# A change to a kernel

A Trainium2 kernel in raw Bass. Each change is traced through the code before it is run; then its result is given, and at the end why.

## The inputs

From the reference program:

~~~python
D_MODEL = 1024
BATCH = 1
SEQ = 2048
DEPTH = 1
DEC_BATCH = 8
DEC_SEQ = 8
PAST_LEN = 16384
PAGE_SIZE = 128
MIX_WIDTH = D_MODEL
CONV_DIM = MIX_WIDTH // 2
CONV_GROUPS = 8
CONV_W = 3
HGRN_DIM = MIX_WIDTH - CONV_DIM
HGRN_HEAD_DIM = 128
HGRN_HEADS = HGRN_DIM // HGRN_HEAD_DIM
HGRN_CHUNK = 64
IN_PROJ_DIM = 3 * CONV_DIM + 4 * HGRN_DIM
N_GROUPS = 4
EXPERTS_PER_GROUP = 8
N_EXPERTS = N_GROUPS * EXPERTS_PER_GROUP
TOP_K = 2
D_EXPERT = D_MODEL // 4
MOE_BLOCK = 128
LN_EPS = 1e-5
RMS_EPS = 1e-6
DEEPNORM_ALPHA = (2 * DEPTH) ** 0.25
DEEPNORM_BETA = (8 * DEPTH) ** -0.25
kernel_name = "hymba_conv_hgrn2_hmoe_deepnorm_step"
_drawn_inputs = setup_inputs
def setup_inputs(seed: int = 0) -> dict:
    key = jax.random.key(seed)
    ks = jax.random.split(key, 20)
    f32 = jnp.float32
    nrm = lambda k, shape, s: jax.random.normal(k, shape, f32) * s
    return {
        "x_prompt": nrm(ks[0], (BATCH, SEQ, D_MODEL), 1.0),
        "x_sample": nrm(ks[1], (DEC_BATCH, DEC_SEQ, D_MODEL), 1.0),
        "state_conv": nrm(ks[2], (DEPTH, DEC_BATCH, CONV_W - 1, CONV_DIM), 1.0),
        "state_hgrn": nrm(ks[3], (DEPTH, DEC_BATCH, HGRN_HEADS, HGRN_HEAD_DIM, HGRN_HEAD_DIM), 0.5),
        "c_prompt": nrm(ks[4], (BATCH, D_MODEL), 1.0),
        "c_sample": nrm(ks[5], (DEC_BATCH, D_MODEL), 1.0),
        "hgrn_lb_logits": nrm(ks[6], (DEPTH, HGRN_DIM), 0.5),
        "w_mod": nrm(ks[7], (DEPTH, D_MODEL, 6 * D_MODEL), 0.5 * D_MODEL ** -0.5),
        "b_mod": nrm(ks[8], (DEPTH, 6 * D_MODEL), 0.02),
        "w_in": nrm(ks[9], (DEPTH, D_MODEL, IN_PROJ_DIM), D_MODEL ** -0.5),
        "conv_w": nrm(ks[10], (DEPTH, CONV_W, CONV_DIM), CONV_W ** -0.5),
        "gnorm_w": 1.0 + nrm(ks[11], (DEPTH, HGRN_HEAD_DIM), 0.02),
        "w_out": nrm(ks[12], (DEPTH, MIX_WIDTH, D_MODEL), DEEPNORM_BETA * MIX_WIDTH ** -0.5),
        "ln_g": 1.0 + nrm(ks[13], (DEPTH, 2, D_MODEL), 0.02),
        "ln_b": nrm(ks[14], (DEPTH, 2, D_MODEL), 0.02),
        "w_router_group": nrm(ks[15], (DEPTH, D_MODEL, N_GROUPS), D_MODEL ** -0.5),
        "w_router_expert": nrm(ks[16], (DEPTH, D_MODEL, N_EXPERTS), D_MODEL ** -0.5),
        "w_e_gate": nrm(ks[17], (DEPTH, N_EXPERTS, D_MODEL, D_EXPERT), D_MODEL ** -0.5),
        "w_e_up": nrm(ks[18], (DEPTH, N_EXPERTS, D_MODEL, D_EXPERT), D_MODEL ** -0.5),
        "w_e_down": nrm(ks[19], (DEPTH, N_EXPERTS, D_EXPERT, D_MODEL), DEEPNORM_BETA * D_EXPERT ** -0.5),
    }
def setup_inputs(seed=0):
    import zlib
    import numpy as np
    out = dict(_drawn_inputs(seed))
    spreads = {}
    factors = {'state_hgrn': 6.848, 'gnorm_w': 112.337, 'state_conv': 4.267}
    for name, (base, spread) in spreads.items():
        noise = np.random.default_rng([zlib.crc32(name.encode()), seed]).standard_normal(out[name].shape)
        drawn = base * np.exp(spread * noise) if base else spread * noise
        out[name] = __import__('jax').numpy.asarray(drawn.astype(out[name].dtype))
    for name, factor in factors.items():
        out[name] = (out[name] * factor).astype(out[name].dtype)
    return out
~~~

## The kernel

This version passes the check below. Parts that the changes do not touch are left out, as marked.

~~~python
from contextlib import ExitStack
import numpy as np
import concourse.bass as bass
from concourse import mybir
P = 128
D = 1024
KT = D // P
SEQ = 2048
DEC_B = 8
DEC_L = 8
NSAMP = DEC_B * DEC_L
NTOK = SEQ + NSAMP
# ... lines 13 to 16 left out
SP_TOK = SEQ // SEGS
# ... lines 18 to 21 left out
CH = 128
NCH = SP_TOK // CH
LEVELS = 7
SLEVELS = 3
XT = SP_TOK // P
NE = 32
NG = 4
EPG = NE // NG
DE = 256
TILES = SEQ // P + 1
CAP = (TILES) * P
RAW = 3
MC = 256
# ... lines 35 to 52 left out
OUTS = [((1, SEQ, D), "float32"), ((DEC_B, DEC_L, D), "float32"), ((1, 1, 2, CONV_DIM), "float32"),
# ... lines 54 to 58 left out
def row_bcast(row, parts):
    return row.partition_broadcast(parts)
def modulation_phase(nc, io, keep, scr):
    NROW = 1 + DEC_B
# ... lines 63 to 69 stand in the diff
        ps = lambda name, shape: ctx.enter_context(nc.psum_tensor(name, shape, F32))
        sem = lambda name: ctx.enter_context(nc.semaphore(name))
        c_rows = sb("c_rows", [NROW, D])
        c_sig = sb("c_sig", [NROW, D])
# ... lines 74 to 81 left out
        blk_idx = sb("blk_idx", [P, CH // 2], I32)
        part_idx = sb("part_idx", [P, 1], I32)
        part_blk = sb("part_blk", [P, LEVELS], I32)
        part_blkf = sb("part_blkf", [P, LEVELS])
        blk_f = sb("blk_f", [P, CH // 2])
# ... lines 87 to 97 left out
        with nc.Block() as block:
# ... lines 99 to 120 left out
                        act.dma_start(head_par[:, h, 5:6], io["gnorm_w"][0].rearrange("(p a) -> p a", a=1)).then_inc(small_in, 16)
                act.wait_ge(c_silud, 2)
                act.activation(lbt[:, 2, :], lbt[:, 1, :], ACT.Sigmoid)
                act.activation(lbt[:, 3, :], lbt[:, 1, :], ACT.Sigmoid, scale=-1.0).then_inc(c_sigd, 1)
# ... lines 125 to 153 stand in the diff
                                   base=DEC_L - 1, pattern=[[DEC_L, DEC_B]], channel_multiplier=-1).then_inc(idx_rdy, 1)
                for l in range(LEVELS):
                    h, nb = 1 << l, CH >> (l + 1)
                    if l:
                        pool.wait_ge(modT_ps, l + 1)
                    pool.iota(blk_idx[:, :].rearrange("p (b h) -> p b h", b=nb),
                              pattern=[[2, nb], [0, h]], base=0, channel_multiplier=0).then_inc(idx_rdy, 1)
            @block.tensor
            def _(pe):
                pe.wait_ge(ident_rdy, 1)
                pe.wait_ge(c_silud, 1)
                for k in range(KT):
                    last = pe.transpose(ps_t[:, k * NROW:(k + 1) * NROW], c_silu[:, k * P:(k + 1) * P], ident[0:NROW, 0:NROW])
                last.then_inc(cT_ps, 1)
                pe.wait_ge(conv_in, 16)
                for h in range(HEADS):
                    last = pe.transpose(ps_x[:, h * 16:(h + 1) * 16], conv_rows[:, h * P:(h + 1) * P], ident[0:16, 0:16])
# ... lines 171 to 216 left out
                    dve.tensor_scalar(keep["lmask"][:, l, :], blk_f[:, :], part_blkf[:, l:l + 1], None, ALU.is_equal)
# ... lines 218 to 248 left out
def mixer_phase(nc, io, keep, scr, outs):
    ident, modT, head_par = keep["ident"], keep["modT"], keep["head_par"]
    lmask, ident_i, A, A_s = keep["lmask"], keep["ident_i"], keep["A"], keep["A_s"]
    x_cols, w_raw, x_in, raw_in = (keep[n] for n in ("x_cols", "w_raw", "x_in", "raw_in"))
    state, conv_carry, conv_state_s, bmask = keep["state"], keep["conv_carry"], keep["conv_state_s"], keep["bmask"]
    TW = SP_TOK + NSAMP
    HW_ = TW // 2
# ... lines 256 to 259 left out
    with ExitStack() as ctx:
        sb = lambda name, shape, dt=F32: ctx.enter_context(nc.sbuf_tensor(name, shape, dt))
        ps = lambda name, shape: ctx.enter_context(nc.psum_tensor(name, shape, F32))
        sem = lambda name: ctx.enter_context(nc.semaphore(name))
        xs_rows = sb("xs_rows", [P, D])
        w_mod = sb("w_mod", [P, KT, MC])
        u_f = sb("u_f", [P, 2, SP_TOK])
        w_hi = sb("w_hi", [P, WS, KT, P], F32R)
        w_lo = sb("w_lo", [P, WS, KT, P], F32R)
# ... lines 269 to 276 stand in the diff
        gg = sb("gg", [P, TW])
        v_tok = sb("v_tok", [P, NCH, P])
        k_tok = sb("k_tok", [P, NCH, P])
        s_chain = sb("s_chain", [P, NCH + 1, P])
        o_tok = sb("o_tok", [P, NCH + 1, P])
        o_sq = sb("o_sq", [P, NCH + 1, P])
        o_ss = sb("o_ss", [P, NCH + 1])
        o_ms = sb("o_ms", [P, NCH + 1])
        o_r = sb("o_r", [P, NCH + 1])
        cvv = sb("cvv", [P, 2 + SP_TOK + DEC_B * (2 + DEC_L)])
        cy = sb("cy", [P, TW])
        y_rec = sb("y_rec", [P, TW])
        ub_hi = sb("ub_hi", [P, KT, TW], F32R)
        ub_lo = sb("ub_lo", [P, KT, TW], F32R)
# ... lines 291 to 293 left out
        vs_msk = sb("vs_msk", [NSAMP, DEC_B, P])
        vs_tok = sb("vs_tok", [NSAMP, P])
        ks_tok = sb("ks_tok", [NSAMP, P])
        qs_msk = sb("qs_msk", [P, DEC_B * (NSAMP + DEC_L)])
# ... lines 298 to 304 left out
        pa = [ps("pa0", [P, 512]), ps("pa1", [P, 512])]
# ... lines 306 to 310 left out
        pa_free = [sem("pa_free0"), sem("pa_free1")]
# ... lines 312 to 314 left out
        gates, q_lev, k_lev = sem("gates"), sem("q_lev"), sem("k_lev")
        hg = sem("hg_ps")
# ... lines 317 to 348 left out
        def wl_view(u, l):
            n = [width(u) >> i if i <= SLEVELS else SP_TOK >> i for i in range(LEVELS + 1)]
            at = sum(n[1:l])
            return wl0[:, 0:n[0]] if l == 0 else wl[:, at:at + n[l]]
        def decay(u, l, n):
# ... lines 354 to 359 stand in the diff
        def like(u, ap):
            return ap[:, :].rearrange("p (a n) -> p a n", a=2) if samples(u) else ap[:, 0:SP_TOK]
        def slot_use(n):
            return n // 2
# ... lines 364 to 369 left out
        with nc.Block() as block:
            @block.sync
            def _(sp):
# ... lines 373 to 380 left out
                def store_conv(u):
# ... lines 382 to 384 left out
                    if samples(u):
                        sp.dma_start(scr["y"][h, :, SEQ:NTOK], cy[:, SP_TOK:TW]).then_inc(yc_out, 16)
                def store_rec(u):
# ... lines 388 to 393 left out
                    if samples(u):
                        sp.dma_start(scr["y"][HEADS + h, :, SEQ:NTOK], y_rec[:, SP_TOK:TW]).then_inc(yr_out, 16)
                def load_mod(i):
                    at = 2 * D + i * MC
# ... lines 398 to 403 left out
                    sp.dma_start(mod_b[:, i % 2, :], row_bcast(io["b_mod"][0, at:at + MC], 1 + DEC_B)).then_inc(mod_in, 16)
# ... lines 405 to 413 left out
                for u in range(UNITS):
# ... lines 415 to 427 left out
                    if u == MOD_UNITS + 1:
                        sp.wait_ge(mod_out, 16 * MOD_N)
                        sp.dma_start(xs_rows[:, 0:KT * NSAMP], io["x_sample_t"]).then_inc(xs_in, 16)
# ... lines 431 to 460 left out
            def _(act):
# ... lines 462 to 478 left out
                def outputs_out(u):
                    if samples(u):
                        act.wait_ge(hg, hg_at[u, "OS"])
# ... lines 482 to 484 left out
                        act.wait_ge(hg, hg_at[u - 1, "OT"])
                        act.activation(o_sq[0:NSAMP, NCH, :], pa[0][0:NSAMP, 0:P], ACT.Square).then_inc(pa_free[0], 1)
                    act.wait_ge(hg, hg_at[u, "O"])
                    if u:
                        act.wait_ge(o_nrm, u)
                        act.wait_ge(hg, hg_at[u - 1, "OT"])
                    act.activation(o_tok[:, 0:NCH, :], po[:, :].rearrange("p (c v) -> p c v", c=NCH), ACT.Copy)
                    act.activation(o_sq[:, 0:NCH, :], po[:, :].rearrange("p (c v) -> p c v", c=NCH), ACT.Square).then_inc(po_free, 1)
# ... lines 493 to 504 left out
                for u in range(UNITS):
# ... lines 506 to 511 left out
                    if u:
                        act.wait_ge(q_lev, 9 * u)
                        act.wait_ge(k_lev, LEVELS * u)
                    act.activation(like(u, wl0), proj(u, 0), ACT.Sigmoid)
                    if u:
                        act.wait_ge(hg, hg_at[u - 1, "SA" if samples(u - 1) else "DS"])
                    act.activation(like(u, kl[:, 0, :]), proj(u, 0), ACT.Sigmoid, scale=-1.0).then_inc(pr_free[n % 2], 1)
# ... lines 519 to 521 left out
                    act.activation(like(u, q0), proj(u, 1), ACT.Sigmoid).then_inc(ev, 1)
# ... lines 523 to 531 left out
                    act.wait_ge(hg, hg_at[u, "VT"])
                    act.activation(v_tok[:, :, :], pt[:, :].rearrange("p (c v) -> p c v", c=NCH), ACT.Copy).then_inc(pt_free, 1)
# ... lines 534 to 541 left out
                    act.wait_ge(hg, hg_at[u, "KT"])
                    act.activation(k_tok[:, :, :], pt[:, :].rearrange("p (c v) -> p c v", c=NCH), ACT.Copy).then_inc(pt_free, 1)
# ... lines 544 to 550 left out
                    if samples(u):
                        act.wait_ge(hg, hg_at[u, "SA"])
# ... lines 553 to 563 left out
            def _(pool):
# ... lines 565 to 568 left out
                for u in range(UNITS):
                    if u:
                        root(u - 1)
                    for l in range(LEVELS):
                        n = width(u) if l < SLEVELS else SP_TOK
                        hh = 1 << l
                        pool.wait_ge(gates, 8 * u + (l + 1))
                        src, dst = blocks(kl[:, l, 0:n], hh), blocks(kl[:, l + 1, 0:n], hh)
# ... lines 577 to 583 left out
            def _(pe):
# ... lines 585 to 604 left out
                    last.then_inc(proj_done, 1)
                def pa_wait(u, step):
                    for b in range(2):
                        if (u, step) in pa_at[b]:
# ... lines 609 to 619 stand in the diff
                    pe.wait_ge(pt_free, 4 * u)
                    for c in range(NCH):
                        last = pe.transpose(pt[:, c * P:(c + 1) * P], vT[:, c * P:(c + 1) * P], ident[:, :])
# ... lines 623 to 639 stand in the diff
                        last = pe.transpose(pt[:, c * P:(c + 1) * P], kl[:, LEVELS, c * P:(c + 1) * P], ident[:, :])
                    last.then_inc(hg, 1)
                def mid_scores(u):
                    pe.wait_ge(q_lev, 9 * u + 7)
                    pa_wait(u, "L23")
                    level(2, pa[0], 0)
                    level(3, pa[0], 256).then_inc(hg, 1)
                    pa_wait(u, "L45")
                    level(4, pa[1], 0)
                    level(5, pa[1], 256).then_inc(hg, 1)
                def last_scores(u):
                    pe.wait_ge(q_lev, 9 * u + 9)
                    pa_wait(u, "L6")
                    level(6, pa[0], 0).then_inc(hg, 1)
# ... lines 654 to 656 left out
                    for c in range(NCH):
                        last = pe.matmul(pt[:, c * P:(c + 1) * P], k_tok[:, c, :], v_tok[:, c, :], start=True, stop=True)
                    last.then_inc(hg, 1)
                    if samples(u):
# ... lines 661 to 665 left out
                        pe.transpose(pa[1][0:NSAMP, 288:288 + P], kl[:, SLEVELS, SP_TOK:TW], ident[:, :]).then_inc(hg, 1)
                def outputs(u):
                    if samples(u):
# ... lines 669 to 678 left out
                        last.then_inc(hg, 1)
                        pa_wait(u, "DS1")
                        pe.matmul(pa[1][:, :], ks_tok[:, :], vs_msk[:, 4:8, :].rearrange("s b v -> s (b v)"), start=True, stop=True).then_inc(hg, 1)
# ... lines 682 to 688 left out
                    last.then_inc(hg, 1)
                    if samples(u):
                        pa_wait(u, "DS0")
                        pe.matmul(pa[0][:, :], ks_tok[:, :], vs_msk[:, 0:4, :].rearrange("s b v -> s (b v)"), start=True, stop=True).then_inc(hg, 1)
                def out_transposes(u):
# ... lines 694 to 697 left out
                    last.then_inc(hg, 1)
                    if samples(u):
                        pa_wait(u, "OST")
                        pe.transpose(pa[1][:, 0:NSAMP], o_sq[0:NSAMP, NCH, :], ident[0:NSAMP, 0:NSAMP]).then_inc(hg, 1)
# ... lines 702 to 750 left out
            def _(dve):
# ... lines 752 to 759 left out
                def convert_samples():
                    dve.wait_ge(xs_in, 16)
                    x3 = xs_rows[:, 0:KT * NSAMP].rearrange("p (kb t) -> p kb t", t=DEC_L)
                    u3 = u_f[:, 0, :].rearrange("p (kb t) -> p kb t", t=DEC_L)
                    m3 = samp_mod[:, :, :].rearrange("p k (b a) -> p (k b) a", a=1)
                    dve.tensor_copy(samp_mod[:, :, :], modT[:, :, 1:1 + DEC_B])
                    dve.drain()
                    dve.tensor_tensor(u3, x3, m3[:, KT * DEC_B:2 * KT * DEC_B, :].broadcast_to([P, KT * DEC_B, DEC_L]), ALU.mult)
                    dve.drain()
                    dve.tensor_tensor(u3, u3, m3[:, 0:KT * DEC_B, :].broadcast_to([P, KT * DEC_B, DEC_L]), ALU.add)
                    dve.drain()
                    us = u_f[:, 0, :].rearrange("p (k t) -> p k t", k=KT)
                    dve.tensor_copy(ub_hi[:, :, SP_TOK:TW], us)
                    dve.drain()
# ... lines 774 to 783 stand in the diff
                    dve.tensor_reduce(o_ss[:, 0:c], o_sq[:, 0:c, :], axis=AX.X, op=ALU.add)
                    dve.drain()
                    dve.tensor_scalar(o_ms[:, 0:c], o_ss[:, 0:c], 1.0 / P, RMS_EPS, ALU.mult, ALU.add)
                    dve.drain().then_inc(o_mean, 1)
                def scale_out(u):
                    c = NCH + 1 if samples(u) else NCH
                    dve.wait_ge(o_rs, u + 1)
                    dve.tensor_tensor(o_sq[:, 0:c, :], o_tok[:, 0:c, :],
                                      o_r[:, 0:c].rearrange("p (c a) -> p c a", a=1).broadcast_to([P, c, P]), ALU.mult)
                    dve.drain().then_inc(o_nrm, 1)
                def sample_state(u):
                    i = u - FIRST_S
                    fade = decay(u, SLEVELS, TW // DEC_L)
                    dve.wait_ge(hg, hg_at[u, "DS1"])
                    if i:
                        dve.wait_ge(s1_out, 16 * i)
                    for b in list(range(4, DEC_B)) + list(range(4)):
                        if b == 0:
                            dve.wait_ge(hg, hg_at[u, "DS0"])
                        at = SP_TOK // DEC_L + b
                        last = dve.scalar_tensor_tensor(s1[:, b, :], s0[:, b, :], fade[:, at:at + 1],
                                                        pa[b // 4][:, (b % 4) * P:(b % 4 + 1) * P], ALU.mult, ALU.add)
                        if b % 4 == 3:
                            last.then_inc(pa_free[b // 4], 1)
                    dve.drain().then_inc(s1_rdy, 1)
                def recurrent_out(u):
                    dve.wait_ge(hg, hg_at[u, "OT"])
# ... lines 811 to 813 left out
                    if samples(u):
                        dve.wait_ge(hg, hg_at[u, "OST"])
                        dve.tensor_tensor(y_rec[:, SP_TOK:TW], pa[1][:, 0:NSAMP], gg[:, SP_TOK:TW], ALU.mult).then_inc(pa_free[1], 1)
# ... lines 817 to 869 left out
                for u in range(UNITS):
# ... lines 871 to 881 left out
                    dve.tensor_scalar(kl[:, 0, 0:w], kl[:, 0, 0:w], par[:, 1:2], None, ALU.mult)
                    dve.drain().then_inc(gates, 1)
                    for l in range(LEVELS):
                        m = (w if l < SLEVELS else SP_TOK) >> l
                        src = decay(u, l, m).rearrange("p (b two) -> p b two", two=2)
                        dve.tensor_tensor(decay(u, l + 1, m // 2), src[:, :, 0], src[:, :, 1], ALU.mult)
# ... lines 888 to 894 left out
                    dve.scalar_tensor_tensor(like(u, q0), proj(u, 1), QSCALE, like(u, q0), ALU.mult, ALU.mult).then_inc(pr_free[(n + 1) % 2], 1)
                    dve.drain().then_inc(q_lev, 1)
                    dve.tensor_tensor(ql[:, 0, 0:w], q0[:, 0:w], wl0[:, 0:w], ALU.mult)
                    dve.drain().then_inc(q_lev, 1)
                    for l in range(LEVELS):
                        m = w if l < SLEVELS else SP_TOK
                        hh = 1 << l
                        src, dst = blocks(ql[:, l, 0:m], hh), blocks(ql[:, l + 1, 0:m], hh)
                        wsrc = decay(u, l, m // hh)
# ... lines 904 to 909 stand in the diff
                    if u == FIRST_S:
                        dve.wait_ge(proj_done, NT * FIRST_S)
                        dve.memset(qs_msk[:, :], 0.0)
                        dve.drain()
                    if samples(u):
                        dve.tensor_copy(qs_msk[:, :].rearrange("p (b t) -> p b t", b=DEC_B)[:, :, 0:DEC_L],
                                        ql[:, SLEVELS, SP_TOK:TW].rearrange("p (b t) -> p b t", b=DEC_B)).then_inc(smsk, 1)
# ... lines 917 to 921 left out
                        low_u(q + 1)
                    split_lo(n + 5)
                    if u == FIRST_S - 1:
                        convert_samples()
# ... lines 926 to 938 stand in the diff
                    place(2, pa[0], 0)
                    dve.drain()
                    place(3, pa[0], 256).then_inc(pa_free[0], 1)
                    dve.drain()
                    dve.wait_ge(hg, hg_at[u, "L45"])
                    place(4, pa[1], 0)
                    dve.drain()
                    place(5, pa[1], 256).then_inc(pa_free[1], 1)
                    split_lo(n + 7)
                    dve.drain()
                    dve.wait_ge(hg, hg_at[u, "L6"])
                    place(6, pa[0], 0).then_inc(pa_free[0], 1)
# ... lines 951 to 953 left out
                    dve.wait_ge(hg, hg_at[u, "DS"])
                    for c in range(NCH):
                        last = dve.scalar_tensor_tensor(s_chain[:, c + 1, :], s_chain[:, c, :], decay(u, LEVELS, NCH)[:, c:c + 1],
                                                        pt[:, c * P:(c + 1) * P], ALU.mult, ALU.add)
                        if c < NCH - 1:
# ... lines 959 to 962 left out
                    if samples(u):
                        dve.wait_ge(st_rdy, u - FIRST_S + 1)
                        dve.copy_predicated(A_s[:, :], ident_i[0:NSAMP, 0:NSAMP], pa[1][0:NSAMP, 0:NSAMP])
                        for l in range(SLEVELS):
                            hh, m = 1 << l, NSAMP // 2
# ... lines 968 to 971 left out
                        last.then_inc(pa_free[1], 1)
                        dve.drain().then_inc(a_rdy, 1)
                        dve.tensor_tensor(vs_msk[:, :, :], vs_tok[:, :].rearrange("s (a v) -> s a v", a=1).broadcast_to([NSAMP, DEC_B, P]),
                                          bmask[:, :].rearrange("s (b a) -> s b a", a=1).broadcast_to([NSAMP, DEC_B, P]), ALU.mult).then_inc(smsk, 1)
# ... lines 976 to 989 left out
def output_phase(nc, io, keep, scr):
    YR = 3
    ident, neg_half, R = keep["ident"], keep["neg_half"], keep["R"]
# ... lines 993 to 996 left out
    with ExitStack() as ctx:
        sb = lambda name, shape, dt=F32: ctx.enter_context(nc.sbuf_tensor(name, shape, dt))
        ps = lambda name, shape: ctx.enter_context(nc.psum_tensor(name, shape, F32))
        sem = lambda name: ctx.enter_context(nc.semaphore(name))
# ... lines 1001 to 1020 left out
        NLIST = (NE + 1) * CAP // P
        slot_i = wo_raw[:, 6, 0:NLIST].bitcast(I32)
        fill = wo_raw[:, 3:6, :].rearrange("p k d -> p (k d)")[:, 0:4 * NLIST].bitcast(I32).rearrange("p (s c) -> p s c", c=4)
# ... lines 1024 to 1046 left out
        with nc.Block() as block:
            @block.sync
            def _(sp):
# ... lines 1050 to 1080 left out
                for b in range(DEC_B):
                    sp.dma_start(mod_s[b * DEC_L:(b + 1) * DEC_L].rearrange("p v d -> p (v d)"),
                                 row_bcast(scr["mod"][b + 1, 0:3 * D], DEC_L)).then_inc(mod_s_in, 16)
# ... lines 1084 to 1144 left out
            def _(pool):
                pool.memset(u2[0:1, 1, :], 0.0)
                pool.memset(logits[:, LAST, :], 0.0)
                pool.iota(R["rows"][:, :, 0, 0], pattern=[[P, T]], base=0, channel_multiplier=1)
                pool.iota(R["rows"][:, :, 1, 0], pattern=[[P, T]], base=0, channel_multiplier=1)
                pool.iota(R["rows"][:, :, 0, 1], pattern=[[2 * P, T]], base=0, channel_multiplier=2)
                pool.iota(R["rows"][:, :, 1, 1], pattern=[[2 * P, T]], base=1, channel_multiplier=2)
                pool.memset(R["rows"][:, :, :, 3], 0)
                pool.iota(R["cj_g"][:, :], pattern=[[1, NG]], base=-NG, channel_multiplier=0, allow_small_or_imprecise_dtypes=True)
                pool.iota(R["cj_e"][:, :], pattern=[[1, NE]], base=-NE, channel_multiplier=0, allow_small_or_imprecise_dtypes=True)
# ... lines 1155 to 1160 stand in the diff
                pool.wait_ge(consts, 1)
                pool.dma_start(scr["u2"][NTOK:NTOK + 1, :], u2[0:1, 1, :]).then_inc(init_out, 16)
                pool.wait_ge(wo_l, KT)
                pool.iota(slot_i[:, :], pattern=[[1, NLIST]], base=0, channel_multiplier=NLIST)
                pool.iota(fill[:, :, 0], pattern=[[0, NLIST]], base=NTOK, channel_multiplier=0)
                pool.memset(fill[:, :, 2:4], 0)
# ... lines 1167 to 1185 left out
                for t in range(T):
                    tile(t)
                    if t == 1:
                        pool.wait_ge(fill_rdy, 1)
                        pool.dma_start(scr["list"].rearrange("(p s) c -> p (s c)", p=P), fill.rearrange("p s c -> p (s c)")).then_inc(list_out, 16)
# ... lines 1191 to 1307 left out
                dve.tensor_copy(R["base"][:, 0, :], R["ecap"][:, :])
# ... lines 1309 to 1333 left out
def load_gate_up(eng, io, keep, e, s):
    for c, (w, landed) in enumerate((("w_e_gate", "wg_in"), ("w_e_up", "wu_in"))):
        eng.dma_start(gate_up_w(keep["gu_raw"], s)[:, :, c, :],
                      io[w][0, bass.ds(e, 1)].rearrange("e (k p) f -> p (e k) f", p=P)).then_inc(keep[landed], 16)
# ... lines 1338 to 1347 left out
def load_down(eng, io, keep, e, s):
    eng.dma_start(keep["dn_w"][:, bass.ds(s, 1), :].rearrange("p a (k n) -> p (a k) n", k=DE // P),
                  io["w_e_down"][0, bass.ds(e, 1)].rearrange("e (k p) n -> p (e k) n", p=P)).then_inc(keep["wd_in"], 16)
def expert_phase(nc, io, keep, scr):
    R = keep["R"]
    T = TILES
    BATCH = ((12, 15), (15, T))
    ident, blk_tab, exp_tab = keep["ident"], keep["blk_tab"], keep["exp_tab"]
# ... lines 1356 to 1363 left out
    with ExitStack() as ctx:
        sb = lambda name, shape, dt=F32: ctx.enter_context(nc.sbuf_tensor(name, shape, dt))
        ps = lambda name, shape: ctx.enter_context(nc.psum_tensor(name, shape, F32))
        sem = lambda name: ctx.enter_context(nc.semaphore(name))
# ... lines 1368 to 1372 left out
        hh = sb("hh", [P, DE])
# ... lines 1374 to 1378 left out
        ecap, pidx, base = R["ecap"], R["pidx"], R["base"]
# ... lines 1380 to 1382 left out
        nb = sb("nb", [P, NE])
# ... lines 1384 to 1386 left out
        odd = sb("odd", [1, 1], I32)
# ... lines 1388 to 1396 left out
        py = ps("py", [P, 1024])
# ... lines 1398 to 1422 left out
        with nc.Block() as block:
            @block.sync
            def _(sp):
# ... lines 1426 to 1446 left out
                for b in range(DEC_B):
                    sp.dma_start(keep["gate_s"][b * DEC_L:(b + 1) * DEC_L, :],
                                 row_bcast(scr["mod"][b + 1, 3 * D:4 * D], DEC_L)).then_inc(g2_in, 16)
# ... lines 1450 to 1459 left out
            def _(pool):
                def place(buf, i):
                    return buf[:, bass.ds(i, 1), :].rearrange("p a c -> p (a c)")
                def fetch_ids(b, at_ring):
                    at = pool.value_load(blk_tab[0:1, bass.ds(P + b, 1)], min_val=0, max_val=(NE + 1) * (CAP // P) - 1)
                    pool.dma_start(place(ids_ring, at_ring), scr["list"][bass.ds(at * P, P), :]).then_inc(ids_in, 16)
                def gather(b, at_ring, half):
                    pool.tensor_copy(ids_now[:, :], place(ids_ring, at_ring)).then_inc(kept, 1)
                    wait_apart(pool, kept, b, tick)
                    pool.indirect_dma_start(xg[:, half, :], None, scr["u2"],
                                            bass.IndirectOffsetOnAxis(ap=ids_now[:, 0:1], axis=0)).then_inc(xg_in, 16)
# ... lines 1471 to 1474 left out
                pool.dma_start(ids_ring[:, 0, :], scr["list"][0:P, :]).then_inc(ids_in, 16)
                pool.wait_ge(ids_in, 16)
                pool.indirect_dma_start(xg[:, 0, :], None, scr["u2"],
                                        bass.IndirectOffsetOnAxis(ap=ids_ring[:, 0, 0:1], axis=0)).then_inc(xg_in, 16)
# ... lines 1479 to 1488 left out
                def block(g, half):
# ... lines 1490 to 1495 left out
                    pool.tensor_copy(ids_cur[:, half, :], place(ids_ring, g % RING)).then_inc(cur, 1)
# ... lines 1497 to 1500 left out
                    pool.indirect_dma_start(scr["y2"], bass.IndirectOffsetOnAxis(ap=ids_cur[:, half, 1:2], axis=0), y_sb[:, half, :], None).then_inc(y_out, 16)
# ... lines 1502 to 1510 left out
            def _(act):
# ... lines 1512 to 1518 left out
                def x_evac(b, half):
                    act.wait_ge(xT_ps, b + 1)
                    act.activation(x_hi[:, bass.ds(half, 1), :].rearrange("p a w -> p (a w)"), px[:, :], ACT.Copy).then_inc(x_h, 1)
# ... lines 1522 to 1524 left out
                def block_work(g, gu_next):
# ... lines 1526 to 1534 left out
                    act.activation(y_sb[:, bass.ds(now, 1), :].rearrange("p a d -> p (a d)"), py[:, :], ACT.Copy,
                                   scale=ids_cur[:, bass.ds(now, 1), 2:3].rearrange("p a c -> p (a c)").bitcast(F32)).then_inc(y_rdy, 1)
# ... lines 1537 to 1556 left out
            def _(dve):
                def split_gu(e, a, last=None):
                    split_low(dve, keep, e, a, dve.snap(e % 2), dve.snap(e % RAW))
                def x_evac(b, half):
                    dve.wait_ge(x_h, b + 1)
                    dve.tensor_tensor(x_lo[:, bass.ds(half, 1), :].rearrange("p a w -> p (a w)"), px[:, :],
                                      x_hi[:, bass.ds(half, 1), :].rearrange("p a w -> p (a w)").bitcast(F32), ALU.subtract).then_inc(x_l, 1)
                def gate(b, half):
# ... lines 1565 to 1567 left out
                    dve.tensor_tensor(hh[:, :], bank(half, DE, GU), gsil[:, :], ALU.mult).then_inc(h_rdy, 1)
# ... lines 1569 to 1592 left out
                src = 0
                step = 1
                while step < NE:
# ... lines 1596 to 1598 left out
                    src, step = 1 - src, step * 2
# ... lines 1600 to 1631 left out
            def _(pe):
# ... lines 1633 to 1671 left out
                def block_step(g, half):
# ... lines 1673 to 1681 left out
                    for k in range(KD):
                        for hf in range(2):
                            at = k * D + hf * 512
# ... lines 1685 to 1690 left out
def combine_phase(nc, io, keep, scr, outs):
    T = TILES
    LAST = T - 1
    R = 6
    with ExitStack() as ctx:
        sb = lambda name, shape, dt=F32: ctx.enter_context(nc.sbuf_tensor(name, shape, dt))
        ps = lambda name, shape: ctx.enter_context(nc.psum_tensor(name, shape, F32))
        sem = lambda name: ctx.enter_context(nc.semaphore(name))
# ... lines 1699 to 1849 left out
    R = {n: sb(n, [P, BT]) for n in ("gmax", "gsum", "psel", "gidx", "m1", "m2", "e1", "dm", "w1", "w2")}
# ... lines 1851 to 1855 left out
        "base": sb("base", [P, T + 1, NE]),
# ... lines 1857 to 1918 left out
def count_rows(pe, keep, rk, a, b, rk_rdy):
# ... lines 1920 to 1922 left out
    pe.matmul(rk[:, 256:256 + n], keep["ones"][:, :], mf, start=True, stop=True).then_inc(rk_rdy, 1)
# ... lines 1924 to 1931 left out
def place_rows(dve, R, rk, a, b, gs_rdy, w_rdy, rk_rdy, done, dest_rdy):
    t, n = slice(0, b - a), b - a
    base, posf, tmp = R["base"], R["posf"][:, t, :], R["tmp"][:, t, :]
# ... lines 1935 to 1959 left out
def scatter_rows(pool, R, scr, a, b, sc_out):
    for t in range(a, b):
        n = NSAMP if t == TILES - 1 else P
        for k in range(2):
            pool.indirect_dma_start(scr["list"], bass.IndirectOffsetOnAxis(ap=R["dest"][0:n, t, k:k + 1], axis=0),
                                    R["rows"][0:n, t, k, :], None).then_inc(sc_out, 16)
def build(nc, io, outs):
    scr = {
        "mod": nc.dram_tensor("mod_scratch", [1 + DEC_B, 4 * D], F32).ap(),
        "y": nc.dram_tensor("y_scratch", [2 * HEADS, P, NTOK], F32).ap(),
        "x1": nc.dram_tensor("x1_scratch", [NTOK, D], F32).ap(),
        "u2": nc.dram_tensor("u2_scratch", [NTOK + 1, D], F32).ap(),
        "list": nc.dram_tensor("list_scratch", [(NE + 1) * CAP, 4], I32).ap(),
        "y2": nc.dram_tensor("y2_scratch", [2 * NTOK + P, D], F32).ap(),
    }
    with ExitStack() as ctx:
# ... lines 1976 to 1985 stand in the diff
        }
        with ExitStack() as mctx:
            mb = lambda name, shape, dt=F32: mctx.enter_context(nc.sbuf_tensor(name, shape, dt))
            keep.update({
                "ident_i": mb("ident_i", [P, P], I32),
                "sel_q": mb("sel_q", [P, 1 + DEC_B]),
                "bmask": mb("bmask", [NSAMP, DEC_B]),
                "lmask": mb("lmask", [P, LEVELS, CH // 2], I32),
                "modT": mb("modT", [P, 2 * KT, 1 + DEC_B]),
                "head_par": mb("head_par", [P, HEADS, 6]),
                "A": mb("A", [P, NCH, CH]),
                "A_s": mb("A_s", [NSAMP, NSAMP]),
# ... lines 1998 to 2003 left out
                "raw_in": [mctx.enter_context(nc.semaphore("raw_in%d" % s)) for s in range(WRAW)],
            })
            modulation_phase(nc, io, keep, scr)
            mixer_phase(nc, io, keep, scr, outs)
# ... lines 2008 to 2013 stand in the diff
        keep.update({"gate_p": sb("gate_p", [P, D]), "gate_s": sb("gate_s", [NSAMP, D]), "ln2": sb("ln2", [P, 2, D])})
        with ExitStack() as ectx:
            for name, slots, width, dt in (("gu_raw", RAW, 2 * KT * DE, F32), ("gu_hi", 2, 2 * KT * DE, F32R),
                                           ("gu_lo", 2, 2 * KT * DE, F32R), ("dn_w", RAW, DE // P * D, F32)):
# ... lines 2018 to 2022 left out
def lay_out(inputs):
# ... lines 2024 to 2030 left out
    a["x_sample_t"] = a["x_sample"].reshape(NSAMP, KT, P).transpose(2, 1, 0).reshape(P, KT * NSAMP)
# ... lines 2032 to 2046 left out
~~~

## The check

Each version is built for the chip and then run in the instruction-level simulator with its race detector on. The run must end, and the outputs must be finite and agree with the reference within bounds. A version can fail by a data race, a semaphore race, a deadlock, NaN or inf, wrong values, a read of memory that it has not written, or a refusal by the build. The simulator fills memory that was never written with NaN and refuses most reads of bytes that still belong to an earlier tile. The race detector takes semaphore waits and drains, with what follows from them, as order. Queue order serves between TensorE's matmuls and transposes, except in the row-tile case below; on another engine it does not order a compute instruction's write after an earlier compute instruction's read, whatever the distance. It also counts as data races, when nothing orders them, two engines on one PSUM bank and 32-partition quadrant, reads included; two matmuls from different row tiles of one tiling mode into one bank and quadrant; and two Pool instructions in which different Q7 cores both read or both write the same 16 partitions, the cores being counted from each operand's start partition. A wait on an engine's compute instruction covers its earlier compute instructions. Most reads of SBUF or PSUM bytes last written under another tensor's name are refused, padding included.

## Change 1, to the kernel above

~~~diff
--- before.py
+++ after.py
@@ -63,7 +63,7 @@
     NT_CH = 2 * D // 512
     WR = 4
     Q = P // 32
-    ident, modT, sel_p, sel_s = keep["ident"], keep["modT"], keep["sel_p"], keep["sel_s"]
+    ident, modT = keep["ident"], keep["modT"]
     head_par = keep["head_par"]
     with ExitStack() as ctx:
         sb = lambda name, shape, dt=F32: ctx.enter_context(nc.sbuf_tensor(name, shape, dt))
@@ -125,29 +125,16 @@
             @block.gpsimd
             def _(pool):
                 pool.memset(ident[:, :], 0.0)
-                pool.memset(sel_p[:, :], 0.0)
-                pool.memset(sel_s[:, :], 1.0)
                 pool.drain()
                 pool.affine_select(out=ident[:, :], in_=ident[:, :], compare_op=ALU.not_equal, fill=1.0,
                                    base=0, pattern=[[-1, P]], channel_multiplier=1)
-                pool.affine_select(out=sel_p[:, :], in_=sel_p[:, :], compare_op=ALU.not_equal, fill=1.0,
-                                   base=0, pattern=[[0, P]], channel_multiplier=1)
-                pool.affine_select(out=sel_s[:, :], in_=sel_s[:, :], compare_op=ALU.is_ge, fill=0.0,
-                                   base=DEC_L, pattern=[[1, NSAMP]], channel_multiplier=-DEC_L)
-                pool.drain()
-                pool.affine_select(out=sel_s[:, :], in_=sel_s[:, :], compare_op=ALU.is_ge, fill=0.0,
-                                   base=-1, pattern=[[-1, NSAMP]], channel_multiplier=DEC_L)
                 pool.drain()
                 pool.tensor_copy(keep["ident_i"][:, :], ident[:, :]).then_inc(ident_rdy, 1)
                 pool.memset(keep["bmask"][:, :], 1.0)
                 pool.memset(keep["neg_half"][:, :], -0.5)
-                pool.memset(keep["ones"][:, :], 1.0)
-                pool.memset(keep["tri"][:, :], 1.0)
                 pool.drain()
                 pool.affine_select(out=keep["bmask"][:, :], in_=keep["bmask"][:, :], compare_op=ALU.is_ge, fill=0.0,
                                    base=0, pattern=[[-DEC_L, DEC_B]], channel_multiplier=1)
-                pool.affine_select(out=keep["tri"][:, :], in_=keep["tri"][:, :], compare_op=ALU.is_ge, fill=0.0,
-                                   base=-1, pattern=[[1, P]], channel_multiplier=-1)
                 pool.iota(part_idx[:, :], pattern=[[0, 1]], base=0, channel_multiplier=1)
                 pool.drain()
                 pool.affine_select(out=keep["bmask"][:, :], in_=keep["bmask"][:, :], compare_op=ALU.is_ge, fill=0.0,
@@ -269,8 +256,8 @@
         vT = sb("vT", [P, TW])
         cbs = sb("cbs", [P, TW])
         ccs = sb("ccs", [P, TW])
-        q0 = sb("q0", [P, TW])
-        ql = sb("ql", [P, LEVELS + 1, TW])
+        qq = sb("qq", [P, LEVELS + 3, TW])
+        q0, ql, q_odd = qq[:, 0, :], qq[:, 1:LEVELS + 2, :], qq[:, LEVELS + 2, :]
         kl = sb("kl", [P, LEVELS + 1, TW])
         wl0 = sb("wl0", [P, TW])
         wl = sb("wl", [P, TW])
@@ -354,6 +341,14 @@
             return wl_view(u, l)[:, 0:n]
         def blocks(ap, h):
             return ap.rearrange("p (b two h) -> p b two h", two=2, h=h)
+        def even_and_left(t0):
+            planes = qq[:, :, :].rearrange("p l t -> p (l t)")[:, t0:t0 + 2 * (TW + 1)].rearrange("p (a t) -> p a t", a=2)
+            return planes[:, :, 0:CH].rearrange("p a (b two) -> p a b two", two=2)[:, :, :, 0]
+        def pair_and_odd(t0):
+            at = blocks(ql[:, 1, t0:t0 + CH], 2)[:, :, 1, :]
+            return bass.AP(at.tensor, at.offset, [list(at.ap[0]), [q_odd.offset - ql[:, 1, :].offset, 2]] + [list(d) for d in at.ap[1:]])
+        def keys_of(l):
+            return CH - (1 << l)
         def proj(u, j):
             slot = pr[(NT * u + j) % 2]
             return slot[:, :].rearrange("p (a n) -> p a n", a=2)[:, :, 0:HW_] if samples(u) else slot[:, 0:SP_TOK]
@@ -609,11 +604,12 @@
                             pe.wait_ge(pa_free[b], pa_at[b][u, step])
                 def level(l, out, col, tok=P, nch=NCH, base=0):
                     hh = 1 << l
+                    keys = keys_of(l) if tok == CH else tok
                     for c in range(nch):
                         t0 = base + c * tok
                         right = blocks(ql[:, l, t0:t0 + tok], hh)[:, :, 1, :]
-                        last = pe.matmul(out[0:tok, col + c * tok // 2:col + (c + 1) * tok // 2],
-                                         kl[:, l, t0:t0 + tok], right, start=True, stop=True)
+                        last = pe.matmul(out[0:keys, col + c * tok // 2:col + (c + 1) * tok // 2],
+                                         kl[:, l, t0:t0 + keys], right, start=True, stop=True)
                     return last
                 def v_transposes(u):
                     pe.wait_ge(ev, 6 * u + 3)
@@ -623,17 +619,19 @@
                     last.then_inc(hg, 1)
                 def first_scores(u):
                     pe.wait_ge(gates, 8 * u + 1)
-                    pe.wait_ge(q_lev, 9 * u + 1)
+                    pe.wait_ge(q_lev, 9 * u + 2)
                     pa_wait(u, "DIAG")
                     for c in range(NCH):
                         last = pe.matmul(pa[0][:, c * P:(c + 1) * P], kl[:, 0, c * P:(c + 1) * P],
-                                         q0[:, c * P:(c + 1) * P], start=True, stop=True)
+                                         even_and_left(c * P), start=True, stop=True)
                     last.then_inc(hg, 1)
                     pe.wait_ge(q_lev, 9 * u + 3)
                     pe.wait_ge(k_lev, LEVELS * u + 1)
                     pa_wait(u, "L01")
-                    level(0, pa[1], 0)
-                    level(1, pa[1], 256).then_inc(hg, 1)
+                    for c in range(NCH):
+                        last = pe.matmul(pa[1][:, c * P:(c + 1) * P], kl[:, 1, c * P:(c + 1) * P],
+                                         pair_and_odd(c * P), start=True, stop=True)
+                    last.then_inc(hg, 1)
                     pe.wait_ge(k_lev, LEVELS * u + LEVELS)
                     pe.wait_ge(pt_free, 4 * u + 1)
                     for c in range(NCH):
@@ -774,10 +772,24 @@
                     dve.tensor_tensor(ub_lo[:, :, SP_TOK:TW], us, ub_hi[:, :, SP_TOK:TW].bitcast(F32), ALU.subtract).then_inc(u_rdy, 1)
                 def place(l, src, col):
                     hh = 1 << l
-                    nb = CH // (2 * hh)
-                    out = A[:, :, :].rearrange("p c (b two h) -> p c b two h", two=2, h=hh)[:, :, :, 1, :]
-                    mask = lmask[:, l, :].rearrange("p (a b h) -> p a b h", a=1, h=hh).broadcast_to([P, NCH, nb, hh])
-                    return dve.copy_predicated(out, mask, src[:, col:col + NCH * P // 2].rearrange("p (c b h) -> p c b h", c=NCH, h=hh))
+                    nb, k = CH // (2 * hh), keys_of(l)
+                    out = A[0:k, :, :].rearrange("p c (b two h) -> p c b two h", two=2, h=hh)[:, :, :, 1, :]
+                    mask = lmask[0:k, l, :].rearrange("p (a b h) -> p a b h", a=1, h=hh).broadcast_to([k, NCH, nb, hh])
+                    return dve.copy_predicated(out, mask, src[0:k, col:col + NCH * P // 2].rearrange("p (c b h) -> p c b h", c=NCH, h=hh))
+                def place_even_and_left():
+                    out = A[:, :, :].rearrange("p c (b two) -> p c two b", two=2)
+                    mask = ident_i[:, :].rearrange("p (a d b two) -> p a d b two", a=1, d=1, two=2)[:, :, :, :, 0]
+                    return dve.copy_predicated(out, mask.broadcast_to([P, NCH, 2, CH // 2]),
+                                               pa[0][:, :].rearrange("p (c two b) -> p c two b", c=NCH, two=2))
+                def place_pair():
+                    out = A[:, :, :].rearrange("p c (b two h) -> p c b two h", two=2, h=2)[:, :, :, 1, :]
+                    mask = lmask[:, 1, :].rearrange("p (a b h) -> p a b h", a=1, h=2).broadcast_to([P, NCH, CH // 4, 2])
+                    return dve.copy_predicated(out, mask, pa[1][:, :].rearrange("p (c two b h) -> p c two b h", c=NCH, two=2, h=2)[:, :, 0])
+                def place_odd():
+                    out = A[:, :, :].rearrange("p c (b two) -> p c b two", two=2)[:, :, :, 1]
+                    mask = ident_i[:, :].rearrange("p (a b two) -> p a b two", a=1, two=2)[:, :, :, 1]
+                    return dve.copy_predicated(out, mask.broadcast_to([P, NCH, CH // 2]),
+                                               pa[1][:, :].rearrange("p (c two b) -> p c two b", c=NCH, two=2)[:, :, 1])
                 def mean_square(u):
                     c = NCH + 1 if samples(u) else NCH
                     dve.wait_ge(o_evac, u + 1)
@@ -904,6 +916,9 @@
                         wleft = wsrc.rearrange("p (b two) -> p b two", two=2)[:, :, 0:1].broadcast_to([P, m // (2 * hh), hh])
                         dve.tensor_tensor(dst[:, :, 1, :], src[:, :, 1, :], wleft, ALU.mult)
                         dve.tensor_copy(dst[:, :, 0, :], src[:, :, 0, :])
+                        if l == 0:
+                            odd = q0[:, 0:SP_TOK].rearrange("p (b j two) -> p b j two", j=2, two=2)[:, :, :, 1]
+                            dve.tensor_copy(blocks(q_odd[:, 0:SP_TOK], 2)[:, :, 1, :], odd)
                         dve.drain().then_inc(q_lev, 1)
                         if l == 1 and u:
                             recurrent_out(u - 1)
@@ -926,13 +941,12 @@
                     dve.wait_ge(ev, 6 * u + 4)
                     dve.scalar_tensor_tensor(like(u, gg), proj(u, 3), par[:, 5:6], like(u, gg), ALU.mult, ALU.mult).then_inc(pr_free[(n + 3) % 2], 1)
                     dve.wait_ge(hg, hg_at[u, "DIAG"])
-                    dve.copy_predicated(A[:, :, :], ident_i[:, :].rearrange("p (a t) -> p a t", a=1).broadcast_to([P, NCH, P]),
-                                        pa[0][:, :].rearrange("p (c t) -> p c t", c=NCH)).then_inc(pa_free[0], 1)
+                    place_even_and_left().then_inc(pa_free[0], 1)
                     dve.drain()
                     dve.wait_ge(hg, hg_at[u, "L01"])
-                    place(0, pa[1], 0)
-                    dve.drain()
-                    place(1, pa[1], 256).then_inc(pa_free[1], 1)
+                    place_pair()
+                    dve.drain()
+                    place_odd().then_inc(pa_free[1], 1)
                     split_lo(n + 6)
                     dve.drain()
                     dve.wait_ge(hg, hg_at[u, "L23"])
@@ -1155,6 +1169,11 @@
                 pool.iota(R["ecap"][:, :], pattern=[[CAP, NE]], base=0, channel_multiplier=0, allow_small_or_imprecise_dtypes=True)
                 pool.iota(R["pidx"][:, :], pattern=[[0, 1]], base=0, channel_multiplier=1, allow_small_or_imprecise_dtypes=True)
                 pool.memset(R["valid"][:, :], 1.0)
+                pool.memset(keep["ones"][:, :], 1.0)
+                pool.memset(keep["tri"][:, :], 1.0)
+                pool.drain()
+                pool.affine_select(out=keep["tri"][:, :], in_=keep["tri"][:, :], compare_op=ALU.is_ge, fill=0.0,
+                                   base=-1, pattern=[[1, P]], channel_multiplier=-1)
                 pool.drain()
                 pool.memset(R["valid"][NSAMP:P, LAST:T], 0.0)
                 pool.drain().then_inc(consts, 1)
@@ -1976,10 +1995,6 @@
         sb = lambda name, shape, dt=F32: ctx.enter_context(nc.sbuf_tensor(name, shape, dt))
         keep = {
             "ident": sb("ident", [P, P]),
-            "ones": sb("ones", [P, P]),
-            "tri": sb("tri", [P, P]),
-            "sel_p": sb("sel_p", [1 + DEC_B, P]),
-            "sel_s": sb("sel_s", [1 + DEC_B, NSAMP]),
             "neg_half": sb("neg_half", [P, 8]),
             "cT": sb("cT", [P, KT, 32]),
             "tick": ctx.enter_context(nc.semaphore("tick")),
@@ -2008,6 +2023,8 @@
         keep.update({
             "blk_tab": sb("blk_tab", [1, 2 * P], I32),
             "exp_tab": sb("exp_tab", [1, NE + 1], I32),
+            "ones": sb("ones", [P, P]),
+            "tri": sb("tri", [P, P]),
             "R": routing_tiles(sb),
         })
         output_phase(nc, io, keep, scr)
~~~

### Trace

1. The hunks in order.
- Modulation unpack: drops `sel_p`, `sel_s`.
- Modulation Pool: drops the building of both and of `ones`, `tri`, with some drains.
- Mixer SBUF: `q0` and `ql` become planes of one `qq`, with a new plane `q_odd`.
- Helpers: `even_and_left`, `pair_and_odd`, `keys_of`.
- PE: `level` with fewer key columns, and new DIAG and L01 matmuls in `first_scores`.
- DVE placing: `place` on k partitions, plus three new placers.
- DVE level loop: one copy into `q_odd` at l = 0.
- DVE unit: calls the new placers.
- Output Pool: builds `ones`, `tri` before `consts`.
- Allocation: four names leave the early `keep`; `ones` and `tri` are allocated after `mctx`.

2. Modulation Pool. What remains is memset `ident`, drain, affine_select in place, drain, tensor_copy to `ident_i` with `ident_rdy`. Each dependent pair keeps a drain. For `bmask`: memset, drain, affine_select, iota of `part_idx`, drain, affine_select. No wait was removed. Whether an omitted line still names `sel_p` or `sel_s` cannot be seen; no printed line does.

3. Shapes of `qq`. `level(1,…,256)` puts NCH·64 = 256 columns after column 256, so NCH = 4, SP_TOK = 512, TW = 576. `qq` has 10 planes: 0 is `q0`, 1 to 8 are `ql[0..7]`, 9 is `q_odd`. The highest `ql` index, LEVELS = 7, is plane 8. Slicing such views, as in `q0[:, 0:w]` and `ql[:, l, …]`, stays inside the planes.

4. Space. The mixer gains one plane, 2304 B per partition. It loses `ones` and `tri` (512 each), `sel_p` (512) and `sel_s` (256), 1792 B in all. Growth is 512 B. The total cannot be formed because many allocations are left out. The output phase loses 768 B.

5. `even_and_left(t0)`. The slice has 2·577 = 1154 columns, split in rows of 577. Row 0 begins at plane 0, token t0; row 1 at t0+577, which is plane 1, token t0+1. Taking every second of 128 gives `q0` at even tokens, then `ql[0]` at odd tokens: 64 + 64 columns. For c = 3, t0 = 384 and the slice ends at 1538 of 5760. The steps are 577 and 2 fp32 elements along the row, with the partition only in dim 0, as the Trainium skill's SBUF page requires.

6. Is `ql[0]` ready at DIAG? The wait was raised to `q_lev, 9 * u + 2`. The first increment follows the drain after `q0`, the second the drain after `ql[:, 0, 0:w]`. Both planes are complete. DVE waits on nothing from DIAG before that second increment in the printed lines, so the higher wait makes no visible cycle.

7. `pair_and_odd(t0)`. `at` is `ql[1]` at tokens t0+4b+2+h, dims [4,32],[1,2]. The added dim steps plane 9 minus plane 2, 7·576 = 4032. Its last element at t0 = 384 is 1152 + 386 + 4032 + 124 + 1 = 5695, below 5760. It has three free dims and 128 moving columns.

8. Who writes `q_odd` there? At l = 0, `odd` is `q0` at 4b+2j+1, shape [P,128,2], copied to tokens 4b+2+j. For b = 0 it carries q0[1], q0[3] at 2, 3; for b = 127, q0[509], q0[511] at 510, 511. Exactly the slots read are written. `dve.drain().then_inc(q_lev, 1)` follows, and this is the third increment, for which L01 waits. The unwritten half of the plane is never addressed.

9. Do the odd diagonals come out right with `kl[1]`? Query scaling multiplies the right half by the left decay, so the keys must scale the left half and keep the right: `kl[1]` at odd tokens equals `kl[0]`. The Pool lines doing it are left out, but `ql`'s recurrence and the state update `s_chain * decay + k_tok·v` need that convention. Then `kl[1][odd]·q0[odd]` is the old diagonal. The wait for `k_lev` at 7u+1 is unchanged.

10. Placement. In DIAG, `ident_i[p, 2b]` selects p = 2b for both halves: A[2b, 2b] from column b and A[2b, 2b+1] from column 64+b. The old level 0 mask compared the key index with 2b, so the selected set is the same. `place_pair` takes half 0 as (b, h), shape [P,4,32,2], matching its mask. `place_odd` takes half 1 with `ident_i[p, 2b+1]`. All three shapes agree, the mask has zero steps only in broadcast dims, and there is one PSUM input each.

11. Ordering of these reads and A's writes. DIAG is followed by drain; `place_pair`, drain, `place_odd`, then `split_lo` and drain. `pa_free[1]` rides on `place_odd`, after the drain behind `place_pair`, so PE's L45 into that bank follows both reads. The increments in `hg` and `pa_free` are the same in number.

12. Could the next unit overwrite early? DVE rewrites `ql[0]` and `q_odd` after its own waits on DIAG and L01 of the earlier unit. ACT rewrites `q0` after `q_lev` 9u, which covers the new copy's read, and after `hg` at DS or SA of u−1, behind DIAG. Later `ql` planes are being written while L01 runs, but its pattern names only planes 2 and 9.

13. Reduced keys. At l = 2 to 6, keys = 124, 120, 112, 96, 64. The last right block of a chunk is never a left block, so dropped rows had zero masks. `place` reads `src[0:k]`, exactly the rows written. Samples pass tok 64 (NSAMP), not CH, and keep all keys. K stays 128, so no second row tile arises.

14. `ones` and `tri` in the output phase. Pool memsets them, drains, selects `tri` in place, drains, memsets `valid`, then drains into `consts`. The drain before the shifted-start `valid[NSAMP:P]` memset remains. Their printed reader, `count_rows` on PE, multiplies by a mask that rests on `cj_g`, `valid` and logits, whose Pool-written part is published by that same `consts`. The exact waits are left out. A PE wait on the DVE mask carries the order onward. No printed line in the first two phases reads either name.

15. The riskiest new access is L01's read of `q_odd` across planes, closed by the drain behind the copy and `pe.wait_ge(q_lev, 9 * u + 3)`. Residual doubts are the 512 B of growth and the unseen waits before `count_rows`. The forecast is a pass.

Verdict before the run: it passes the check (chance of passing: 85 in 100).

### Result

The version passed the check. It also gave the right result on a Trainium2 chip.

## Why change 1 passed

A near version failed with a data race:

~~~text
RaceCondition: Serialization hazard (Pool instruction with Q7 core 4 writing SBUF partitions 64-79 then Pool instruction with Q7 core 0 writing SBUF partitions 64-79): the earlier instruction is Pool instruction #275 and engine Pool is only synchronized with Pool instructions through #274 when the current instruction issues; two Q7 cores both reading, or both writing, the same 16 SBUF partitions at the same time can corrupt data and hang the Pool engine (seen on trn2 hardware). Make the Pool engine wait for the earlier instruction's completion before it issues the current one.
Earlier instruction:
[cut]
~~~

From that version to this one:

~~~diff
--- before.py
+++ after.py
@@ -1175,4 +1175,5 @@
                 pool.affine_select(out=keep["tri"][:, :], in_=keep["tri"][:, :], compare_op=ALU.is_ge, fill=0.0,
                                    base=-1, pattern=[[1, P]], channel_multiplier=-1)
+                pool.drain()
                 pool.memset(R["valid"][NSAMP:P, LAST:T], 0.0)
                 pool.drain().then_inc(consts, 1)
~~~

The place most easily broken is the Pool queue in the output phase. The `tri` `affine_select` writes 128 partitions from start 0, so Q7 core 4 writes partitions 64-79. The next compute instruction, `pool.memset(R["valid"][NSAMP:P, LAST:T], 0.0)`, starts at partition 64, so its core 0 writes the same partitions. The bytes differ, but the message's rule is about two cores writing the same 16 partitions without the Pool engine having waited. The GPSIMD page also says consecutive Pool instructions are no barrier between cores.

The near version lacks the `pool.drain()` between these two instructions. Its message says Pool is synchronized only through #274 when the later write issues, and the earlier one is #275. The instructions are not named. #275 is likely the select, since the memsets of `ones`, `tri` and `valid` stand before the preceding drain. The later one is likely the shifted memset. The added drain makes the select complete first.

In the kernel before the change, `tri` was built in the modulation phase, and in the output phase a drain separated the memset of `valid` from its shifted part. The near version on a chip: not run.

In the attention rewrite, L01's read of `q_odd` is ordered by `pe.wait_ge(q_lev, 9 * u + 3)` behind the `q_odd` copy's drain.

The trace in hindsight. The forecast was right. Step 14 decided it: it names the drain before the shifted-start memset, though not the overlap of cores 4 and 0 that makes it necessary. Step 15 ranked `q_odd` as riskiest; its closing wait is real.

Step 1 says "with some drains": exactly one drain is removed. Step 14 calls `count_rows` "Their printed reader": its printed line reads only `keep["ones"]`; no reader of `tri` is printed.

Recounted and right: 512 B growth, offsets 1538 and 5695 of 5760, keys 124 to 64. Steps 9, 10 and 13 rest on left-out lines of the key recurrence or `lmask`; step 14 on the waits before `count_rows`. The pass settles the space doubt and those waits for the simulator; the chip run separately gave the right result.

To carry over. When Pool set-up work is moved next to a Pool instruction whose operand starts at another partition, count the Q7 cores from each operand's start and check that a drain or wait separates writes to the same 16 partitions, even when the tiles differ.
